# A change to a kernel

A Trainium2 kernel in raw Bass. Each change is traced through the code before it is run; then its result is given, and at the end why.

## The inputs

From the reference program:

~~~python
D_MODEL = 1024
BATCH = 1
SEQ = 256
DEPTH = 1
D_MIX = 2 * D_MODEL
ATTN_WIDTH = D_MIX // 2
SB_HEAD_DIM = 64
SB_HEADS = ATTN_WIDTH // SB_HEAD_DIM
SB_BLOCK = 128
SSD_WIDTH = D_MIX - ATTN_WIDTH
SSD_HEAD_DIM = 64
SSD_HEADS = SSD_WIDTH // SSD_HEAD_DIM
SSD_GROUPS = 2
SSD_STATE = 128
SSD_CONV_K = 4
SSD_CHUNK = 128
SSD_CONV_CH = SSD_WIDTH + 2 * SSD_GROUPS * SSD_STATE
IN_SPLITS = (ATTN_WIDTH, ATTN_WIDTH, ATTN_WIDTH, SSD_WIDTH, SSD_WIDTH,
             SSD_GROUPS * SSD_STATE, SSD_GROUPS * SSD_STATE, SSD_HEADS)
D_IN = sum(IN_SPLITS)
MEM_LEN = 256
XA_HEADS = 4
XA_HEAD_DIM = D_MODEL // XA_HEADS
D_FF = 2816
EPS = 1e-6
ATTN_HEADS = 8
ATTN_KV_HEADS = 2
ATTN_GROUP = ATTN_HEADS // ATTN_KV_HEADS
ATTN_HEAD_DIM = 64
ATTN_WIDTH_2 = ATTN_HEADS * ATTN_HEAD_DIM
KV_WIDTH = ATTN_KV_HEADS * ATTN_HEAD_DIM
WINDOW = 128
ATTN_BLOCK = 128
HGRN_HEADS = 4
HGRN_DK = 128
HGRN_DV = 128
HGRN_WIDTH = HGRN_HEADS * HGRN_DK
HGRN_V_WIDTH = HGRN_HEADS * HGRN_DV
def setup_inputs(seed=0):
    out = dict(first_inputs(seed))
    for name, value in second_inputs(seed + 1).items():
        if name != "x":
            out[name + "_2"] = value
    return out
def setup_inputs(seed=0):
    import zlib
    import numpy as np
    out = dict(_drawn_inputs(seed))
    spreads = {}
    factors = {'ffn1_pre_g': 2.783,
     'ffn1_post_g': 3.715,
     'conv_b': 3.043,
     'ssd_norm_g': 3.923,
     'attn_norm_g': 4.078,
     'mix_post_g': 3.105,
     'xa_pre_g': 3.593,
     'xa_post_g': 3.559,
     'ffn2_pre_g': 4.792,
     'ffn2_post_g': 16.88,
     'norm_mix_g_2': 5.718,
     'attn_sinks_2': 109.515,
     'hgrn_lb_logits_2': 8.0,
     'hgrn_norm_g_2': 8.0,
     'norm_ffn_g_2': 31.904,
     'norm_final_g_2': 23.091}
    for name, (base, spread) in spreads.items():
        noise = np.random.default_rng([zlib.crc32(name.encode()), seed]).standard_normal(out[name].shape)
        drawn = base * np.exp(spread * noise) if base else spread * noise
        out[name] = __import__('jax').numpy.asarray(drawn.astype(out[name].dtype))
    for name, factor in factors.items():
        out[name] = (out[name] * factor).astype(out[name].dtype)
    return out
~~~

## The kernel

This version passes the check below. Parts that the changes do not touch are left out, as marked.

~~~python
import collections
import math
from contextlib import ExitStack
import concourse.bass as bass
from concourse import mybir
F32 = mybir.dt.float32
U32 = mybir.dt.uint32
I32 = mybir.dt.int32
F32R = mybir.dt.float32r
ALU = mybir.AluOpType
ACT = mybir.ActivationFunctionType
AX = mybir.AxisListType
P = 128
D = 1024
T = 256
EPS = 1e-6
NRAW = 4
NCONV = 2
NFF = 11
# ... lines 20 to 29 left out
        self.engine, self.own, self.n, self.met, self.named = engine, own, 0, {}, {}
    def wait_ge(self, sem, value):
        if self.met.get(sem, 0) < value:
            self.met[sem] = value
            self.engine.wait_ge(sem, value)
    def mark(self, name=""):
        self.n += 1
        self.named.setdefault(name, []).append(self.n)
        return 1
    def nth(self, name, k):
        return self.named[name][k - 1] if k > 0 else 0
# ... lines 41 to 43 left out
def weight_plan(A):
    plan, first = [], {}
# ... lines 46 to 96 left out
def body(nc, ctx, A, out):
    S = Signals(nc, ctx)
    pe, act, dve = Lane(nc.tensor, S["tensor"]), Lane(nc.scalar, S["scalar"]), Lane(nc.vector, S["vector"])
    pool, sp = Lane(nc.gpsimd, None), Lane(nc.sync, None)
    plan, first = weight_plan(A)
    def sb(name, shape, dt=F32):
        return ctx.enter_context(nc.sbuf_tensor(name, shape, dt))
# ... lines 104 to 107 left out
    PG = sb("PG", [P, 160])
# ... lines 109 to 111 left out
    with ExitStack() as under:
        under.enter_context(nc.sbuf_tensor("below", [P, 4608], F32))
        W3 = under.enter_context(nc.sbuf_tensor("W3", [P, 4096], F32R))
    AR = sb("AR", [P, 14604])
# ... lines 116 to 130 stand in the diff
        smallat[0] += n
        return small[:, smallat[0] - n:smallat[0]]
    def ar(off, *shape):
        v = AR[:, off:off + math.prod(shape)]
# ... lines 135 to 139 left out
    def two(v):
        return v.rearrange("p (a b) -> p a b", a=2)
    def four(v):
        return v.rearrange("p (a b) -> p a b", a=4)
    def heads(v, n):
        return v.rearrange("p (h d) -> p h d", h=n)
    col, n_rows1 = {}, 0
# ... lines 147 to 150 left out
        col[name] = n_rows1
# ... lines 152 to 154 left out
    def pg(name, c):
        return PG[:, col[name] + c:col[name] + c + 1]
    ROWS = ("ffn1_post_g", "mix_post_g", "xa_post_g", "ffn2_post_g", "norm_ffn_g_2", "norm_final_g_2")
# ... lines 158 to 167 left out
    RB = dict.fromkeys(("ffn1", "ffn2", "mix2"), ar(13824, 256))
    RB["mix"] = ar(9472, 256)
    sg = [ar(256 * i, 256) for i in range(4)]
    sgu = [ar(1024 + 256 * i, 256) for i in range(4)]
# ... lines 172 to 222 left out
               sel=a2(2, 16), idx=a2u(16), e=a2(16), s=a2(1), r=a2(1), nb=a2(1), a=a2(16), g=a2(16), w=a2(16))
          for _ in range(3)]
# ... lines 225 to 234 stand in the diff
                                        "xa_post", "ffn2_pre", "ffn2_post", "mix2_pre", "peer", "final"))}
    PRE = {"xa": 0}
    POST = {"ffn1": 0, "mix": 1, "xa": 2, "ffn2": 3}
    TURN = {"ffn1": 0, "mix": 1, "mem": 2, "xa": 3, "ffn2": 4, "mix2": 5, "peer": 6}
# ... lines 239 to 246 stand in the diff
    WBUF += [tuple(YY[:, a:a + 8, :].rearrange("p a b -> p (a b)") for a in (b, b + 8)) for b in (16, 0)]
    W2 = [first["w_out_2"] - 1] + [first["w_out_2_rest"] - 1 + i for i in range(3)]
    WBUF += [(W3[:, 0:2048], W3[:, 2048:4096])]
    buf_of = {W2[0]: 2, W2[3]: 3, W2[1]: 4}
    in_turn = [k for k in range(NSPLIT) if k not in buf_of]
# ... lines 252 to 281 stand in the diff
        return j >= LAG and j - LAG not in V_DVE
# ... lines 283 to 289 stand in the diff
            s = ring[0]
            ring.rotate(-1)
# ... lines 292 to 301 left out
            if table == "V" and row % 16 == 15:
                unit_done[row // 16] = len(pe_no)
# ... lines 304 to 313 stand in the diff
        def ring(*banks):
            n = [0]
# ... lines 316 to 319 left out
        ball, b47, b03, b45 = ring(*range(8)), ring(4, 5, 6, 7), ring(0, 1, 2, 3), ring(5, 4)
        zb, yb, b67 = ring(0, 1, 2, 3), ring(6, 7), ring(6, 7)
        def mm(out_, lhsT, rhs, start, stop=True):
            return nc.tensor.matmul(out_, lhsT, rhs, start=start, stop=stop, skip_group_check=True)
        def mm3(out_, w, x, start, stop):
# ... lines 325 to 330 stand in the diff
            return mm(out_, x[0], w[1], False, stop)
        def wait_warm(b, n):
            pe.wait_ge(*freed[b])
            pe.wait_ge(S["const"], 13)
            for _ in range(n):
                mm(bank[b], ident, cst[:, 4:8, :].rearrange("p a b -> p (a b)"), True)
        def piece(kt, gone_by):
            k = taken[0]
            taken[0] += 1
            gone[k] = gone_by
            if k:
                pe.wait_ge(S["lo"], k + 1)
            else:
                pe.wait_ge(S["lo_first"], 1)
            return operand(k, kt)
        def operand(k, kt):
            return [x.rearrange("p (k n) -> p k n", k=kt) for x in WBUF[buf_of[k]]]
        def wcols(w, c, a, n):
            return w[0][:, c, a:a + n], w[1][:, c, a:a + n]
        def xtok(x, c, half):
            return [v[:, c, half * 128:half * 128 + 128] for v in x]
        def tile2(i, w, nt, done, n):
            for r in range(2):
                for c in range(8):
                    pe.wait_ge(S["turned"], 4 * nt + c // 2 + 1)
# ... lines 356 to 373 left out
        def wide(n, nt, banks, done, n0, evicted):
            for j in range(n):
                bb = [banks(), banks()]
# ... lines 377 to 449 left out
        def row_scale(name, b):
            at_bank["rb", name] = b
            pe.wait_ge(*freed[b])
            pe.wait_ge(S["rstd"], 2 * NORM[name + "_pre"] + 2)
            for half in range(2):
                ins = mm(bank[b][:, half * 128:half * 128 + 128], rs[:, half:half + 1].broadcast_to([P, P]), ident,
# ... lines 456 to 495 stand in the diff
            for i in range(4):
                freed[i] = (S["post_g"], 2 * POST[name] + i // 2 + 1)
        pe.wait_ge(S["const"], 6)
        pe.wait_ge(S["gain0"], 16)
        nc.tensor.transpose(bank[7][:, 0:8], AR[0:8, 0:128], ident[0:8, 0:8]).then_inc(pe.own, pe.mark("gain_t"))
        freed[7] = (S["pg"], 1)
        turn_x()
        ffn("ffn1", TURN["ffn1"])
        wait_warm(4, 1)
        nt = TURN["mix"]
        turn_raw("mix", POST["ffn1"], ball)
        for j in product(tile2, 4, nt, ball, "win", 0, lambda j: (S["q_out"], j + 1)):
            if j == 1:
                row_scale("mix", ball())
# ... lines 510 to 569 left out
        freed[i] = (S["dt_in"], 1)
# ... lines 571 to 573 left out
        for half in range(2):
# ... lines 575 to 598 left out
        freed[i] = (S["xt_out"], 5)
# ... lines 600 to 604 left out
        freed[i] = (S["da"], 1)
# ... lines 606 to 612 left out
        freed[i] = (S["cb"], 1)
# ... lines 614 to 688 left out
        for half in range(2):
# ... lines 690 to 702 left out
        for half in range(2):
# ... lines 704 to 745 left out
        for half in range(2):
# ... lines 747 to 750 left out
        freed[i] = (S["akv"], 1)
# ... lines 752 to 823 left out
        for half in range(2):
# ... lines 825 to 846 left out
        for half in range(2):
# ... lines 848 to 901 left out
        def out_half(half, jp, end, part=range(2)):
# ... lines 903 to 909 left out
        def turn_half(half):
            for q in range(2):
                i = at_bank["turn_half", half, q] = b45()
                pe.wait_ge(*freed[i])
                pe.wait_ge(S["xn"], 5 if half else q + 3)
                for r in range(4):
# ... lines 916 to 922 stand in the diff
                piece(2, ("out1", (3, 1, 2, 4)[jp]))
            if jp == 2:
# ... lines 925 to 932 left out
        def scores(i, halves, banks):
            b = at_bank["psc", i, halves[0]] = banks()
            pe.wait_ge(*freed[b])
            pe.wait_ge(S["pq"], SCORED[i, halves[0]])
            pe.wait_ge(S["keysT"], 4)
            for half in halves:
                for r in range(2):
                    c0 = half * 256 + r * 128
                    ins = mm(bank[b][:, c0:c0 + 128], qp[:, 2 * (i % 2) + r, half * 128:half * 128 + 128],
# ... lines 942 to 970 stand in the diff
            for i, w in ((0, w0), (1, w1)):
                first_query(i, 1, w, b03)
                scores(i, (1,), b03)
# ... lines 974 to 987 stand in the diff
        def item(j):
            if not on_pe(j):
# ... lines 990 to 1004 left out
        for what, n in SCHEDULE:
            if what == "query":
                query()
            if what == "tile":
                query_tile(*n)
            if what == "scores":
                scores(n, (0, 1), b03)
# ... lines 1012 to 1017 stand in the diff
    def conv(x, k, kt):
        return WBUF[buf_of[k]][x].rearrange("p (k n) -> p k n", k=kt)
    def act_program():
        cursor = [0]
        def hi():
            k = DVE_HI.stop if cursor[0] in DVE_HI else cursor[0]
            cursor[0] = k + 1
            n = load_of(k)
            v, kt = raw_view(n)
            act.wait_ge(S["raw%d" % (n % NRAW)], raw_at[n])
            if before_in_buf(k) is not None:
                act.wait_ge(pe.own, pe.nth(*gone[before_in_buf(k)]))
            nc.scalar.activation(conv(0, k, kt), v, ACT.Copy).then_inc(act.own, act.mark("hi"))
        def square(name, half, src, to, sem, n, junk=JA):
# ... lines 1032 to 1034 left out
            nc.scalar.activation(junk[:, 0:src.shape[-1]], src, ACT.Square, accum_out=to).then_inc(act.own, act.mark("ssq"))
# ... lines 1036 to 1042 left out
        def turn(name, gain, pairs=range(4)):
            q = TURN[name]
            for pr in pairs:
                b = bank[at_bank["turn", q, pr]]
                act.wait_ge(pe.own, pe.nth("tr", 4 * q + pr + 1))
                act.wait_ge(S["pg"], 1 if name == "ffn1" else 2)
# ... lines 1049 to 1053 left out
        def ffn(f):
            for i in range(NFF):
# ... lines 1056 to 1058 left out
                hi()
                if i == 0 and f == 0:
                    square("ffn1_pre", 0, H[:, 0, :], ssq[:, 0:1], S["x0"], 16)
# ... lines 1062 to 1077 stand in the diff
            nc.scalar.activation(sg[j % 4], sg[j % 4], ACT.Silu).then_inc(act.own, act.mark("silu"))
        def gated_hi(f, i, r):
            j, J = 2 * i + r, 22 * f + 2 * i + r
            act.wait_ge(S["gated"], J + 1)
            if i >= 3:
                act.wait_ge(pe.own, pe.nth("acc", 2 * (ACC["ffn2" if f else "ffn1"] + i - 3) + 2))
            nc.scalar.activation(YY[:, 4 * (i % 3) + r, :], sgu[j % 4], ACT.Copy).then_inc(act.own, act.mark("ghi"))
        nc.scalar.dma_start(H[:, 1, :], A["x"][0, P:2 * P, :]).then_inc(S["x1"], 16)
        for name, n in GAINS:
            nc.scalar.dma_start(AR[col[name]:col[name] + n, 0:128],
                                A[name][0].rearrange("(c p) -> c p", p=P)).then_inc(
                                    S["gains" if col[name] else "gain0"], 16)
        nc.scalar.dma_start(AR[0:48, 128:256], A["conv_w"][0].rearrange("k (c p) -> (k c) p", p=P)).then_inc(S["gains"], 16)
        turn("ffn1", "ffn1_pre_g", (0, 1))
        cursor[0] = 1
        act.wait_ge(S["raw0"], raw_at[0])
        nc.scalar.activation(conv(0, 0, 8)[:, 0:4, :], raw_view(0)[0][:, 0:4, :], ACT.Copy).then_inc(act.own, act.mark("hi_first"))
        nc.scalar.activation(conv(0, 0, 8)[:, 4:8, :], raw_view(0)[0][:, 4:8, :], ACT.Copy).then_inc(act.own, act.mark("hi"))
        turn("ffn1", "ffn1_pre_g", (2, 3))
        for v, name, n in ((dtb, "dt_bias", 16), (alog, "a_log", 16), (dsk, "d_skip", 16), (sink, "attn_sinks_2", 8)):
            nc.scalar.dma_start(v, A[name][0].unsqueeze(0).broadcast_to([P, n])).then_inc(S["head_rows"], 16)
        nc.scalar.dma_start(LB[:, :, :], A["hgrn_lb_logits_2"].unsqueeze(0).broadcast_to([P, 2, 512])).then_inc(S["head_rows"], 16)
        ffn(0)
        postnorm("ffn1")
        nc.scalar.dma_start(wdt, A["w_in"][0].rearrange("(c p) n -> p c n", p=P)[:, :, 5632:5648]).then_inc(S["wdt"], 16)
# ... lines 1103 to 1111 left out
        nc.scalar.activation(wdt_[0], wdt, ACT.Copy).then_inc(act.own, act.mark("wdt_hi"))
# ... lines 1113 to 1249 left out
        for half in range(2):
# ... lines 1251 to 1287 left out
        for half in range(2):
# ... lines 1289 to 1306 left out
        for half in range(2):
# ... lines 1308 to 1330 left out
        for half in range(2):
# ... lines 1332 to 1347 left out
        for jp in range(2):
            act.wait_ge(pe.own, pe.nth("ob_sum", jp + 1))
            act.wait_ge(pe.own, pe.nth("a_mm", 2))
            nc.scalar.activation(rb[jp], two(bank[2 + jp]), ACT.Ln, scale=1.0 / 128, bias=eps_c).then_inc(S["ob_ln"], 1)
# ... lines 1352 to 1354 left out
        for jp in range(2):
            act.wait_ge(S["yh_f"], jp + 1)
            nc.scalar.activation(yh[0][:, 2 * jp:2 * jp + 2, :], rb[jp], ACT.Copy).then_inc(act.own, act.mark("yh_hi"))
            hi()
        for p in range(4):
            if p:
                hi()
# ... lines 1362 to 1370 stand in the diff
                                 two(bank[at_bank["pq", i, half]][:, 0:256]), ACT.Copy).then_inc(S["pq"], 1)
        def first_scores(i, half):
            act.wait_ge(pe.own, pe.nth("psc_mm", SCORED[i, half]))
            nc.scalar.activation(SC[half][:, 2 * i:2 * i + 2, :],
                                 two(bank[at_bank["psc", i, half]][:, half * 256:half * 256 + 256]),
# ... lines 1376 to 1381 stand in the diff
        nc.scalar.activation(H[:, 0, 0:512], bank[0], ACT.Copy).then_inc(S["h2"], 1)
        turn_half(0)
        squares(0)
        def xn_out(half):
            act.wait_ge(*(S["psc"], 10) if half else (S["mg"], 2))
            act.wait_ge(S["xn"], half + 4)
            act.wait_ge(S["rstd"], 2 * NORM["peer"] + half + 1)
            nc.scalar.activation(xn_ps[half], xn2[half], ACT.Copy, scale=rs[:, half:half + 1]).then_inc(
                act.own, act.mark("xn_out"))
        xn_out(0)
# ... lines 1392 to 1397 stand in the diff
            gates(0)
            first_query(1, 0)
            first_scores(1, 0)
# ... lines 1401 to 1406 stand in the diff
            a = 2 * (i % 2)
# ... lines 1408 to 1413 stand in the diff
            nc.scalar.activation(SC[0][:, 2 * i:2 * i + 2, :], two(b[:, 0:256]), ACT.Copy, scale=rs[:, 0:1])
            nc.scalar.activation(SC[1][:, 2 * i:2 * i + 2, :], two(b[:, 256:512]), ACT.Copy,
                                 scale=rs[:, 1:2]).then_inc(S["psc"], 1)
        def gates(n):
            x = un[n % 3]
            act.wait_ge(S["best"], n + 1)
            nc.scalar.activation(x["nb"], x["best"][:, 0:1], ACT.Copy, scale=-1.0).then_inc(act.own, act.mark())
# ... lines 1421 to 1432 left out
        def item(j):
            n, kk = j // 16, j % 16
            if on_pe(j):
# ... lines 1436 to 1439 left out
                nc.scalar.activation(diag[nd % 8], ident, ACT.Copy, scale=un[m % 3]["w"][:, mk:mk + 1]).then_inc(S["diag"], 1)
# ... lines 1441 to 1450 left out
        for what, n in SCHEDULE:
# ... lines 1452 to 1461 left out
    def dve_program():
        cursor = [0]
        def lo():
            k = cursor[0]
            cursor[0] += 1
            n = load_of(k)
            v, kt = raw_view(n)
            if k in DVE_HI:
                dve.wait_ge(S["raw%d" % (n % NRAW)], raw_at[n])
                dve.wait_ge(pe.own, pe.nth(*gone[before_in_buf(k)]))
                nc.vector.tensor_copy(conv(0, k, kt), v).then_inc(dve.own, dve.mark())
                dve.wait_ge(dve.own, dve.n)
            else:
                dve.wait_ge(act.own, act.nth("hi", k + 1 - (len(DVE_HI) if k >= DVE_HI.stop else 0)))
            nc.vector.tensor_tensor(conv(1, k, kt), v, conv(0, k, kt).bitcast(F32), ALU.subtract).then_inc(S["lo"], 1)
        def mean_sq(name, half, ms, ss, n, coef=1.0):
# ... lines 1478 to 1496 left out
        def postnorm(name, row, coef):
            for half in range(2):
# ... lines 1499 to 1508 left out
                for a, sem in ((0, "post_left"), (512, "post")):
                    v = H[:, half, a:a + 512]
                    nc.vector.scalar_tensor_tensor(out=v, in0=XN[:, half, a:a + 512], scalar=rs[:, half:half + 1], in1=v,
                                                   op0=ALU.mult, op1=ALU.add).then_inc(S[sem], 1)
        def turn(name, gain, pairs=range(4)):
            q = TURN[name]
            if name != "ffn1":
                dve.wait_ge(S["pg"], 2)
            for pr in pairs:
                b = bank[at_bank["turn", q, pr]]
                dve.wait_ge(act.own, act.nth("tr_hi", 4 * q + pr + 1))
                for cc in range(2):
                    c = 2 * pr + cc
                    h_, src = XH[:, c, :].bitcast(F32), b[:, cc * 256:cc * 256 + 256]
# ... lines 1523 to 1525 left out
                    else:
                        ins = nc.vector.tensor_tensor(XL[:, c, :], src, h_, ALU.subtract)
                ins.then_inc(S["turned"], 1)
        def ffn(f):
            aside = window_bias() if f else forget_bound()
            for i in range(NFF):
# ... lines 1532 to 1570 stand in the diff
            nc.vector.tensor_tensor(YY[:, a + 2, :], sgu[j % 4], YY[:, a, :].bitcast(F32),
                                    ALU.subtract).then_inc(S["gsplit"], 1)
        def window_bias():
            dve.wait_ge(S["mask"], 5)
            for h in range(8):
                nc.vector.scalar_tensor_tensor(out=bias[:, h, :], in0=df, scalar=-(2.0 ** -(h + 1)), in1=ng,
                                               op0=ALU.mult, op1=ALU.add).then_inc(S["bias"], 1)
                if h % 2:
                    yield
        def forget_bound():
# ... lines 1581 to 1583 left out
            nc.vector.tensor_tensor(lt[:, 0:2, :], LB[:, :, :], lt[:, 2, :].unsqueeze(1).broadcast_to([P, 2, 512]),
                                    ALU.subtract).then_inc(S["lb"], 1)
            yield
            dve.wait_ge(act.own, act.nth("lb_exp", 1))
            nc.vector.tensor_tensor(lt[:, 1, :], lt[:, 0, :], lt[:, 1, :], ALU.add).then_inc(dve.own, dve.mark())
# ... lines 1589 to 1595 left out
            nc.vector.tensor_scalar(LB[:, 1, :], LB[:, 0, :], -1.0, 1.0, ALU.mult, ALU.add).then_inc(S["lb"], 1)
        dve.wait_ge(pe.own, pe.nth("gain_t", 1))
        nc.vector.tensor_copy(PG[:, 0:8], bank[7][:, 0:8]).then_inc(S["pg"], 1)
# ... lines 1599 to 1677 left out
        for half in range(2):
# ... lines 1679 to 1792 left out
        for half in range(2):
# ... lines 1794 to 1799 left out
        for half in range(2):
# ... lines 1801 to 1837 left out
        for half in range(2):
# ... lines 1839 to 1916 left out
        for half in range(2):
# ... lines 1918 to 1942 left out
        for jp in range(2):
# ... lines 1944 to 1952 left out
            nc.vector.tensor_tensor(yh[1][:, 2 * jp:2 * jp + 2, :], rb[jp], yh[0][:, 2 * jp:2 * jp + 2, :].bitcast(F32),
                                    ALU.subtract).then_inc(S["yh"], 1)
        def merge(p):
# ... lines 1956 to 1965 left out
            nc.vector.tensor_tensor(m, a, m, ALU.add).then_inc(S["mg"], 1)
        def merged_lo(p):
            g = slice(2 * p, 2 * p + 2)
            dve.wait_ge(act.own, act.nth("mg_hi", p + 1))
            nc.vector.tensor_tensor(XL[:, g, :], mt[p % 2], XH[:, g, :].bitcast(F32), ALU.subtract).then_inc(S["merged"], 1)
# ... lines 1971 to 1978 left out
        merged_lo(2)
        lo()
# ... lines 1981 to 1989 stand in the diff
            dve.wait_ge(pe.own, pe.nth("out0", 4))
            dve.wait_ge(S["h2"], nb)
            nc.vector.tensor_tensor(xn2[0][:, c], bank[nb], GB[:, 0, c], ALU.mult).then_inc(S["xn"], 1)
        turn_half(0)
        mean_sq("peer", 0, msq[:, 0:1], ssq[:, 0:1], D)
        def top16(src, v, i):
            nc.vector.max(v[:, 0:8], src).then_inc(dve.own, dve.mark())
            dve.wait_ge(dve.own, dve.n)
            nc.vector.max_index(i[:, 0:8], v[:, 0:8], src).then_inc(dve.own, dve.mark())
            dve.wait_ge(dve.own, dve.n)
            nc.vector.match_replace(src, v[:, 0:8], src, -3.0e38).then_inc(dve.own, dve.mark())
            dve.wait_ge(dve.own, dve.n)
            nc.vector.max(v[:, 8:16], src).then_inc(dve.own, dve.mark())
# ... lines 2003 to 2124 left out
        def item(j):
# ... lines 2126 to 2135 left out
            if j >= 256 and not on_pe(j):
# ... lines 2137 to 2141 left out
                nc.vector.scalar_tensor_tensor(out=H[:, 1, :], in0=spots[s], scalar=un[m % 3]["w"][:, mk:mk + 1],
                                               in1=H[:, 1, :], op0=ALU.mult, op1=ALU.add).then_inc(S["v_add"], 1)
# ... lines 2144 to 2149 left out
            if j < 256 and kk % LAG == LAG - 1:
                g = kk // LAG
                v = slice(LAG * g, LAG * g + LAG)
                dve.wait_ge(act.own, act.nth("gelu", 2 * n + g + 1))
                dve.wait_ge(dve.own, dve.nth("gate_r", n + 1))
                nc.vector.scalar_tensor_tensor(out=x["w"][:, v], in0=x["e"][:, v], scalar=x["r"], in1=x["g"][:, v],
                                               op0=ALU.mult, op1=ALU.mult).then_inc(S["w"], 1)
# ... lines 2157 to 2167 stand in the diff
        finish_last()
    def pool_program():
# ... lines 2170 to 2172 left out
        def rstd(name, half, dst, src):
            pool.wait_ge(S["const"], 15)
            pool.wait_ge(dve.own, dve.nth("msq", 2 * NORM[name] + half + 1))
            nc.gpsimd.tensor_tensor(dst, src, half_c[:, 0:1], ALU.pow).then_inc(S["rstd"], 1)
# ... lines 2177 to 2179 left out
        nc.gpsimd.memset(ident, 0.0).then_inc(S["const"], 1)
# ... lines 2181 to 2186 left out
        select(ident, 0, [[-1, P]], 1, ALU.not_equal, 1.0).then_inc(S["const"], 1)
# ... lines 2188 to 2215 left out
        for half in range(2):
# ... lines 2217 to 2249 left out
        for half in range(2):
# ... lines 2251 to 2256 left out
        for what, n in SCHEDULE:
            if what != "items":
                continue
            for j in n:
# ... lines 2261 to 2273 left out
                if j == LAG - 1:
                    rstd("peer", 1, rs[:, 1:2], msq[:, 1:2])
                if j in FINISH and FINISH[j] == 2:
                    rstd("final", 0, rs[:, 0:1], msq[:, 0:1])
        rstd("final", 1, rs[:, 1:2], msq[:, 1:2])
    def sp_program():
# ... lines 2280 to 2291 stand in the diff
                sp.wait_ge(S["lo"], (n if n <= MEM + NRAW else n - 1) - NRAW + 1)
            if type(src) is tuple:
                v = RAW[:, s, :].rearrange("p (k r q n) -> p k r q n", k=8, r=2, q=2)
                for r in range(2):
                    for q in range(2):
                        nc.sync.dma_start(v[:, :, r, q, :], src[q][:, :, 64 * r:64 * r + 64]).then_inc(S["raw%d" % s], 16)
                return
            v, _ = raw_view(n)
            nc.sync.dma_start(v, src).then_inc(S["raw%d" % s], 16)
        def row_gain(i):
            src = A[ROWS[i]] if ROWS[i] == "norm_final_g_2" else A[ROWS[i]][0]
            nc.sync.dma_start(GB[:, i % 2, :], src.unsqueeze(0).broadcast_to([P, D])).then_inc(S["row%d" % (i % 2)], 16)
# ... lines 2304 to 2308 left out
        for n in range(4, len(plan)):
            load(n)
            if n == 73:
                sp.wait_ge(S["post_g"], 2 * POST["mix"] + 2)
                row_gain(3)
            if n == 79:
                sp.wait_ge(pe.own, pe.nth("xs", 4))
                row_gain(2)
            if n == 83:
                sp.wait_ge(S["post_g"], 2 * POST["xa"] + 2)
# ... lines 2319 to 2355 left out
~~~

## The check

Each version is built for the chip and then run in the instruction-level simulator with its race detector on. The run must end, and the outputs must be finite and agree with the reference within bounds. A version can fail by a data race, a semaphore race, a deadlock, NaN or inf, wrong values, a read of memory that it has not written, or a refusal by the build. The simulator fills memory that was never written with NaN and refuses most reads of bytes that still belong to an earlier tile. The race detector takes semaphore waits and drains, with what follows from them, as order. Queue order serves between TensorE's matmuls and transposes, except in the row-tile case below; on another engine it does not order a compute instruction's write after an earlier compute instruction's read, whatever the distance. It also counts as data races, when nothing orders them, two engines on one PSUM bank and 32-partition quadrant, reads included; two matmuls from different row tiles of one tiling mode into one bank and quadrant; and two Pool instructions in which different Q7 cores both read or both write the same 16 partitions, the cores being counted from each operand's start partition. A wait on an engine's compute instruction covers its earlier compute instructions. Most reads of SBUF or PSUM bytes last written under another tensor's name are refused, padding included.

## Change 1, to the kernel above

~~~diff
--- before.py
+++ after.py
@@ -116,15 +116,16 @@
     AU = AR[:, :].bitcast(U32)
     RAW = sb("RAW", [P, NRAW, 2048])
     with ExitStack() as early:
-        YY, XH, XL = [early.enter_context(nc.sbuf_tensor(n, [P, k, T], F32R)) for n, k in (("YY", 32), ("XH", 8), ("XL", 8))]
+        YY = early.enter_context(nc.sbuf_tensor("YY", [P, 32, T], F32R))
+        XX = early.enter_context(nc.sbuf_tensor("XX", [P, 2, 8, T], F32R))
         WH, WL = [early.enter_context(nc.sbuf_tensor(n, [P, NCONV, 2048], F32R)) for n in ("WH", "WL")]
     GS = sb("GS", [P, 20, D])
     ps = ctx.enter_context(nc.psum_tensor("ps", [P, 8, 512], F32))
     bank = [ps[:, i, :] for i in range(8)]
     pair = [ps[:, 2 * i:2 * i + 2, :].rearrange("p a b -> p (a b)") for i in range(4)]
     xn_ps = (pair[3], pair[0])
-    NT = (XH[:, :, :], XL[:, :, :])
-    XF = GS[:, 8:10, :].rearrange("p a (b n) -> p (a b) n", n=T)
+    XH, XL = XX[:, 0, :, :], XX[:, 1, :, :]
+    NT = (XH, XL)
     ident, ones, negtri, negones, tri_le, tri_gt, bt_le, bt_gt = [cst[:, i, :] for i in range(8)]
     smallat = [0]
     def sm(n):
@@ -225,10 +226,11 @@
     cand = [a2(256), a2(256)]
     oh = a2(2, 16, 16)
     diag = [a2(P) for _ in range(8)]
-    spots = [GS[:, i, :] for i in (0, 1, 2, 3, 4, 5, 6, 7, 10, 11)]
-    AFTER_OUT = len(spots)
+    spots = [GS[:, i, :] for i in range(8)]
     spots += [a2(D), ar(3072, D), ar(4096, D), ar(5120, D), LB[:, :, :].rearrange("p a b -> p (a b)")]
     EARLY = len(spots)
+    spots += [GS[:, i, :] for i in range(8, 20)]
+    spots += [RAW[:, i // 2, D * (i % 2):D * (i % 2) + D] for i in range(8)]
     assert at[0] <= 14604
     SCALES = {"ffn1": 0, "mix": 1, "ffn2": 2, "mix2": 3}
     NORM = {n: i for i, n in enumerate(("ffn1_pre", "ffn1_post", "mix_pre", "mem", "ssd", "ssd1", "mix_post", "xa_pre",
@@ -239,8 +241,7 @@
     ACC = {"ffn1": 0, "w_out": 11, "wo": 19, "ffn2": 23}
     ACC_END = {"ffn1": 11, "mix": 19, "xa": 23, "ffn2": 34}
     MEM = first["mem"]
-    PQ = first["peer_q"]
-    NSPLIT = PQ - 1
+    NSPLIT = len(plan) - 1
     def load_of(k):
         return k if k < MEM else k + 1
     WBUF = [(WH[:, i, :], WL[:, i, :]) for i in range(NCONV)]
@@ -252,30 +253,25 @@
     buf_of.update({k: i % NCONV for i, k in enumerate(in_turn)})
     def before_in_buf(k):
         return next((j for j in range(k - 1, -1, -1) if buf_of[j] == buf_of[k]), None)
-    QW = [RAW[:, (PQ + i) % NRAW, :] for i in range(4)]
-    QW += [GS[:, a + 2 * buf_of[k]:a + 2 * buf_of[k] + 2, :].rearrange("p a n -> p (a n)")
-           for k in in_turn[-2:] for a in (12, 16)]
-    spots += [v[:, D * r:D * r + D] for v in QW for r in range(2)]
-    spots += [GS[:, 8, :], GS[:, 9, :]]
     DVE_HI = range(first["w_in"] + 13, first["w_in"] + 19)
     gone = {}
     at_bank = {}
     LAG = 8
-    SCHEDULE = [("query", 0), ("tile", (2, 0)), ("tile", (2, 1)), ("items", range(0, 6)), ("evict", 2), ("tile", (3, 0)),
-                ("scores", 2), ("items", range(6, 8)), ("keep", 2), ("tile", (3, 1)), ("items", range(8, 10)), ("evict", 3),
-                ("items", range(10, 11)), ("scores", 3), ("items", range(11, 13)), ("keep", 3)]
-    j = 13
-    for i in range(4, 8):
-        t = 15 + 11 * (i - 4)
+    SCHEDULE = [("query", 0), ("tile", (2, 0)), ("tile", (2, 1)), ("items", range(0, 5)), ("lo", 2), ("items", range(5, 7)),
+                ("lo", 3), ("items", range(7, 8)), ("evict", 2), ("scores", 2), ("items", range(8, 9)), ("keep", 2)]
+    j = 9
+    for i in range(3, 8):
+        t = 12 + 10 * (i - 3)
         SCHEDULE += [("items", range(j, t)), ("tile", (i, 0)), ("items", range(t, t + 2)), ("tile", (i, 1)),
                      ("items", range(t + 2, t + 4)), ("evict", i), ("items", range(t + 4, t + 5)), ("scores", i),
                      ("items", range(t + 5, t + 7)), ("keep", i)]
         j = t + 7
     SCHEDULE += [("items", range(j, 256 + LAG))]
-    OPEN = {s: (0, ("out1", 4 if s < AFTER_OUT else 1)) for s in range(EARLY)}
-    for i, j in enumerate((12, 13, 16, 20, 30, 41, 52, 63)):
-        OPEN.update({EARLY + 2 * i + r: (j, ("pq_mm", i + 3)) for r in range(2)})
-    OPEN.update({EARLY + 16 + r: (64, ("pq_mm", 10)) for r in range(2)})
+    Q = first["peer_q"] - 1
+    OPEN = {s: (0, ("out1", 4 if s < 8 else 1)) for s in range(EARLY)}
+    OPEN.update({s: (64, ("psc_mm", 10)) for s in range(EARLY, EARLY + 12)})
+    for i, j in enumerate((16, 24, 34, 44)):
+        OPEN.update({EARLY + 12 + 2 * i + r: (j, ("lo", Q + 4 + i + 1)) for r in range(2)})
     SCORED = {(i, half): (1 + i + 2 * half if i < 2 else i + 3) for i in range(8) for half in range(2)}
     V_DVE = (248, 250, 252, 254, 255)
     def on_pe(j):
@@ -283,7 +279,7 @@
     slot, slot_free, pe_no, dve_no, unit_done = {}, {}, {}, {}, {}
     fills, left, ring = [0] * len(spots), {s: OPEN[s][1] for s in OPEN}, collections.deque()
     for j in range(256 + LAG):
-        ring.extendleft(sorted((s for s in OPEN if OPEN[s][0] == j), key=lambda s: (s < AFTER_OUT, s), reverse=True))
+        ring.extendleft(sorted((s for s in OPEN if OPEN[s][0] == j), key=lambda s: (s < 8, s), reverse=True))
         for table, row in (("U", j), ("V", j - LAG)):
             if not 0 <= row < 256:
                 continue
@@ -304,10 +300,8 @@
     FINISH = {150: 0, 154: 1, 157: 2, 162: 3}
     CHOOSE = {max(1, 16 * m - 23): m for m in range(1, 16)}
     GATES = {max(5, 16 * m - 18): m for m in range(1, 16)}
-    raw_n, raw_at = [0] * NRAW, []
-    for n, src in enumerate(plan):
-        raw_n[n % NRAW] += 64 if type(src) is tuple else 16
-        raw_at.append(raw_n[n % NRAW])
+    def both(f, i, r, up):
+        return 4 * (NFF * f + i) + 2 * up + r + 1
     def pe_program():
         freed = [(S["const"], 0)] * 8
         taken = [0]
@@ -325,6 +319,9 @@
             mm(out_, w[0], x[0], start, False)
             mm(out_, w[0], x[1], False, False)
             return mm(out_, w[1], x[0], False, stop)
+        def mm2(b, w, c, start, stop):
+            mm(two(bank[b]), w[0], XX[:, :, c, :], start, False)
+            return mm(bank[b][:, 0:256], w[1], XH[:, c, :], False, stop)
         def mm3x(out_, w, x, start, stop):
             mm(out_, x[0], w[0], start, False)
             mm(out_, x[1], w[0], False, False)
@@ -456,40 +453,39 @@
                          half == 0)
             ins.then_inc(pe.own, pe.mark("rb"))
             freed[b] = (S["rb"], SCALES[name] + 1)
-        def gains():
-            pe.wait_ge(*freed[7])
+        def gains(b):
+            pe.wait_ge(*freed[b])
             pe.wait_ge(S["gains"], 16 * 11)
-            nc.tensor.transpose(bank[7][:, 0:n_rows1], AR[0:n_rows1, 0:128], ident[0:n_rows1, 0:n_rows1])
-            nc.tensor.transpose(bank[7][:, 112:160], AR[0:48, 128:256], ident[0:48, 0:48]).then_inc(pe.own, pe.mark("gain_t"))
-            freed[7] = (S["pg"], 2)
+            nc.tensor.transpose(bank[b][:, 0:n_rows1], AR[0:n_rows1, 0:128], ident[0:n_rows1, 0:n_rows1])
+            nc.tensor.transpose(bank[b][:, 112:160], AR[0:48, 128:256], ident[0:48, 0:48]).then_inc(pe.own, pe.mark("gain_t"))
+            freed[b] = (S["pg"], 2)
         def ffn(name, nt):
             f = 0 if name == "ffn1" else 1
             def down(i):
                 v = YY[:, 4 * (i % 3):4 * (i % 3) + 4, :]
                 accumulate(name, i, NFF, (v[:, 0:2, :], v[:, 2:4, :]), 0, "gsplit", 22 * f + 2 * i + 2)
             for i in range(NFF):
-                bb = [b47(), b47()]
                 for q in range(2):
                     w = piece(8, ("gate_mm", NFF * f + i + 1) if q == 0 else ("gu", 22 * f + 2 * i + 2))
                     for r in range(2):
-                        at_bank["gu", 22 * f + 2 * i + r] = bb[r]
-                        pe.wait_ge(*freed[bb[r]])
+                        b = 4 + 2 * q + r
+                        pe.wait_ge(*freed[b])
                         for c in range(8):
                             if c == 4:
                                 pe.wait_ge(S["lo"], 1)
                             pe.wait_ge(S["turned"], 4 * nt + c // 2 + 1)
-                            ins = mm3(bank[bb[r]][:, q * 256:q * 256 + 256], wcols(w, c, r * 128, 128),
-                                      (XH[:, c, :], XL[:, c, :]), c == 0, c == 7)
+                            ins = mm2(b, wcols(w, c, r * 128, 128), c, c == 0, c == 7)
+                        freed[b] = (S["halves"], both(f, i, r, q))
                         if q:
                             ins.then_inc(pe.own, pe.mark("gu"))
+                        elif r == 0:
+                            ins.then_inc(pe.own, pe.mark("gate_first"))
                         if i == 0 and q == 1 and r == 0:
-                            row_scale(name, 6)
+                            row_scale(name, 0)
                             if f == 0:
-                                gains()
+                                gains(1)
                     if q == 0:
                         ins.then_inc(pe.own, pe.mark("gate_mm"))
-                for r in range(2):
-                    freed[bb[r]] = (S["gated"], 22 * f + 2 * i + r + 1)
                 if i:
                     down(i - 1)
             down(NFF - 1)
@@ -916,7 +912,7 @@
                     ins = nc.tensor.transpose(bank[i][:, r * 128:r * 128 + 128],
                                               xn2[half][:, (4 * q + r) * 128:(4 * q + r + 1) * 128], ident)
                 ins.then_inc(pe.own, pe.mark("tr_half"))
-                freed[i] = (S["xf_dve" if q else "xf_act"], half + 1)
+                freed[i] = (S["turned"], 4 * TURN["peer"] + 2 * half + q + 1)
         add_h(0)
         for jp in range(4):
             if jp:
@@ -942,29 +938,26 @@
                              keys[:, r * 8 + i, :], True)
             ins.then_inc(pe.own, pe.mark("psc_mm"))
             freed[b] = (S["psc"], SCORED[i, halves[0]])
-        def query_w(i):
-            pe.wait_ge(S["raw%d" % ((PQ + i) % NRAW)], raw_at[PQ + i])
-            return QW[i].rearrange("p (c n) -> p c n", c=8)
         def first_query(i, half, w, banks):
             b = at_bank["pq", i, half] = banks()
             pe.wait_ge(*freed[b])
             for r in range(2):
                 for c in range(8):
-                    pe.wait_ge(S["xf_dve" if c // 4 else "xf_act"], half + 1)
-                    ins = mm(bank[b][:, r * 128:r * 128 + 128], w[:, c, r * 128:r * 128 + 128],
-                             XF[:, c, half * 128:half * 128 + 128], c == 0, c == 7)
+                    pe.wait_ge(S["turned"], 4 * TURN["peer"] + 2 * half + c // 4 + 1)
+                    ins = mm3(bank[b][:, r * 128:r * 128 + 128], wcols(w, c, r * 128, 128), xtok(NT, c, half),
+                              c == 0, c == 7)
             ins.then_inc(pe.own, pe.mark("pq_mm"))
             freed[b] = (S["pq"], SCORED[i, half])
         def query():
             b01 = ring(0, 1)
             pe.wait_ge(S["xn"], 4)
-            w0 = query_w(0)
+            w0 = piece(8, ("pq_mm", 3))
             first_query(0, 0, w0, b01)
             scores(0, (0,), b01)
             out_half(1, 2, False)
             out_half(1, 0, False)
             out_half(1, 3, True)
-            w1 = query_w(1)
+            w1 = piece(8, ("pq_mm", 4))
             first_query(1, 0, w1, b01)
             scores(1, (0,), b01)
             turn_half(1)
@@ -974,14 +967,14 @@
         asked = {}
         def query_tile(i, r):
             if r == 0:
-                asked[i] = query_w(i), b03()
+                asked[i] = piece(8, ("pq_mm", i + 3)), b03()
                 at_bank["pq", i, 0] = asked[i][1]
                 pe.wait_ge(*freed[asked[i][1]])
             w, b = asked[i]
             for c in range(8):
-                pe.wait_ge(S["xf_act"], 2)
-                pe.wait_ge(S["xf_dve"], 2)
-                ins = mm(bank[b][:, r * 256:r * 256 + 256], w[:, c, r * 128:r * 128 + 128], XF[:, c, :], c == 0, c == 7)
+                pe.wait_ge(S["turned"], 4 * TURN["peer"] + 4)
+                ins = mm3(bank[b][:, r * 256:r * 256 + 256], wcols(w, c, r * 128, 128), (XH[:, c, :], XL[:, c, :]),
+                          c == 0, c == 7)
             if r == 1:
                 ins.then_inc(pe.own, pe.mark("pq_mm"))
                 freed[b] = (S["pq"], SCORED[i, 0])
@@ -1012,6 +1005,10 @@
             if what == "items":
                 for j in n:
                     item(j)
+    raw_n, raw_at = [0] * NRAW, []
+    for n, src in enumerate(plan):
+        raw_n[n % NRAW] += 64 if type(src) is tuple else 16
+        raw_at.append(raw_n[n % NRAW])
     def raw_view(n):
         kt = 8 if type(plan[n]) is tuple else plan[n].shape[1]
         return RAW[:, n % NRAW, :].rearrange("p (k n) -> p k n", k=kt), kt
@@ -1062,16 +1059,32 @@
                     square("ffn1_pre", 1, H[:, 1, :], ssq[:, 1:2], S["x1"], 16)
                 if i == 0 and f == 1:
                     prenorm("ffn2", 2 * POST["xa"] + 1)
+                gate_part(f, i, 0)
+                gate_part(f, i, 1)
                 hi()
                 silu(f, i, 0)
+                silu(f, i, 1)
+                up_part(f, i, 0)
+                gated_hi(f, i, 0)
                 if 0 < i < NFF - 1:
                     hi()
-                gated_hi(f, i, 0)
+                up_part(f, i, 1)
                 if i == NFF - 1:
                     hi()
-                silu(f, i, 1)
                 gated_hi(f, i, 1)
             hi()
+        def gate_part(f, i, r):
+            j, J = 2 * i + r, 22 * f + 2 * i + r
+            act.wait_ge(pe.own, pe.nth("gate_mm" if r else "gate_first", NFF * f + i + 1))
+            if j >= 4:
+                act.wait_ge(S["gated"], J - 3)
+            nc.scalar.activation(sg[j % 4], bank[4 + r][:, 256:512], ACT.Copy).then_inc(act.own, act.mark("gate_part"))
+        def up_part(f, i, r):
+            j, J = 2 * i + r, 22 * f + 2 * i + r
+            act.wait_ge(pe.own, pe.nth("gu", J + 1))
+            if j >= 4:
+                act.wait_ge(S["gsplit"], J - 3)
+            nc.scalar.activation(sgu[j % 4], bank[6 + r][:, 256:512], ACT.Copy).then_inc(act.own, act.mark("up_part"))
         def silu(f, i, r):
             j, J = 2 * i + r, 22 * f + 2 * i + r
             act.wait_ge(S["gscaled"], J + 1)
@@ -1362,9 +1375,10 @@
             act.wait_ge(S["mg"], p + 1)
             nc.scalar.activation(XH[:, 2 * p:2 * p + 2, :], mt[p % 2], ACT.Copy).then_inc(act.own, act.mark("mg_hi"))
         def turn_half(half):
-            act.wait_ge(pe.own, pe.nth("tr_half", 2 * half + 1))
-            nc.scalar.activation(XF[:, 0:4, half * 128:half * 128 + 128], four(bank[at_bank["turn_half", half, 0]]),
-                                 ACT.Copy).then_inc(S["xf_act"], 1)
+            for q in range(2):
+                act.wait_ge(pe.own, pe.nth("tr_half", 2 * half + q + 1))
+                nc.scalar.activation(XH[:, 4 * q:4 * q + 4, half * 128:half * 128 + 128],
+                                     four(bank[at_bank["turn_half", half, q]]), ACT.Copy).then_inc(act.own, act.mark("tr_half"))
         def first_query(i, half):
             act.wait_ge(pe.own, pe.nth("pq_mm", SCORED[i, half]))
             nc.scalar.activation(qp[:, 2 * i:2 * i + 2, half * 128:half * 128 + 128],
@@ -1376,6 +1390,7 @@
                                  ACT.Copy, scale=rs[:, half:half + 1]).then_inc(S["psc"], 1)
         def squares(half):
             square("peer", half, H[:, half, :], ssq[:, half:half + 1], S["h2"], 2 * half + 2, ar(1024, D))
+        hi()
         act.wait_ge(pe.own, pe.nth("out0", 4))
         nc.scalar.activation(H[:, 0, 512:1024], bank[1], ACT.Copy).then_inc(S["h2"], 1)
         act.wait_ge(S["xn"], 3)
@@ -1392,6 +1407,7 @@
         def query():
             first_query(0, 0)
             first_scores(0, 0)
+            hi()
             act.wait_ge(pe.own, pe.nth("out1", 4))
             nc.scalar.activation(H[:, 1, :], pair[1], ACT.Copy).then_inc(S["h2"], 2)
             squares(1)
@@ -1401,6 +1417,7 @@
             turn_half(1)
             for i in range(2):
                 first_query(i, 1)
+                hi()
                 act.wait_ge(S["rstd"], 2 * NORM["peer"] + 2)
                 first_scores(i, 1)
         def evict(i):
@@ -1408,6 +1425,8 @@
             act.wait_ge(pe.own, pe.nth("pq_mm", SCORED[i, 0]))
             act.wait_ge(pe.own, pe.nth("psc_mm", SCORED[i - 2, 1]))
             nc.scalar.activation(qp[:, a:a + 2, :], two(bank[at_bank["pq", i, 0]]), ACT.Copy).then_inc(S["pq"], 1)
+            if i + 2 < 8:
+                hi()
         def keep(i):
             act.wait_ge(pe.own, pe.nth("psc_mm", SCORED[i, 0]))
             b = bank[at_bank["psc", i, 0]]
@@ -1532,39 +1551,40 @@
                 lo()
                 if i == 0:
                     scales("ffn2" if f else "ffn1", 0.5)
-                lo()
-                if i == 0:
+                    lo()
                     scales_out("ffn2" if f else "ffn1")
                     if f == 0:
                         dve.wait_ge(pe.own, pe.nth("gain_t", 2))
-                        nc.vector.tensor_copy(PG[:, 8:n_rows1], bank[7][:, 8:n_rows1])
-                        nc.vector.tensor_copy(PG[:, 112:160], bank[7][:, 112:160]).then_inc(S["pg"], 1)
+                        nc.vector.tensor_copy(PG[:, 8:n_rows1], bank[1][:, 8:n_rows1])
+                        nc.vector.tensor_copy(PG[:, 112:160], bank[1][:, 112:160]).then_inc(S["pg"], 1)
                 gate_scaled(f, i, 0)
-                gated(f, i, 0)
-                if i == NFF - 1:
-                    gated_lo(f, i, 0)
                 gate_scaled(f, i, 1)
                 if i:
                     lo()
-                if i < NFF - 1:
-                    gated_lo(f, i, 0)
+                gated(f, i, 0)
+                gated_lo(f, i, 0)
+                if 0 < i < NFF - 1:
+                    lo()
                 gated(f, i, 1)
+                if i == NFF - 1:
+                    lo()
                 gated_lo(f, i, 1)
                 if i:
                     next(aside, None)
             lo()
         def gate_scaled(f, i, r):
             j, J = 2 * i + r, 22 * f + 2 * i + r
-            dve.wait_ge(pe.own, pe.nth("gu", J + 1))
-            nc.vector.tensor_tensor(sg[j % 4], bank[at_bank["gu", J]][:, 0:256], RB["ffn1"],
-                                    ALU.mult).then_inc(S["gscaled"], 1)
+            dve.wait_ge(act.own, act.nth("gate_part", J + 1))
+            nc.vector.tensor_tensor(sg[j % 4], bank[4 + r][:, 0:256], sg[j % 4], ALU.add).then_inc(S["halves"], 1)
+            dve.wait_ge(S["halves"], both(f, i, r, 0))
+            nc.vector.tensor_tensor(sg[j % 4], sg[j % 4], RB["ffn1"], ALU.mult).then_inc(S["gscaled"], 1)
         def gated(f, i, r):
             j, J = 2 * i + r, 22 * f + 2 * i + r
+            dve.wait_ge(act.own, act.nth("up_part", J + 1))
+            nc.vector.tensor_tensor(sgu[j % 4], bank[6 + r][:, 0:256], sgu[j % 4], ALU.add).then_inc(S["halves"], 1)
+            dve.wait_ge(S["halves"], both(f, i, r, 1))
             dve.wait_ge(act.own, act.nth("silu", J + 1))
-            if j >= 4:
-                dve.wait_ge(act.own, act.nth("ghi", J - 3))
-            nc.vector.tensor_tensor(sgu[j % 4], bank[at_bank["gu", J]][:, 256:512], sg[j % 4],
-                                    ALU.mult).then_inc(S["gated"], 1)
+            nc.vector.tensor_tensor(sgu[j % 4], sgu[j % 4], sg[j % 4], ALU.mult).then_inc(S["gated"], 1)
         def gated_lo(f, i, r):
             j, J, a = 2 * i + r, 22 * f + 2 * i + r, 4 * (i % 3) + r
             dve.wait_ge(act.own, act.nth("ghi", J + 1))
@@ -1981,9 +2001,12 @@
         merged_lo(3)
         lo()
         def turn_half(half):
-            dve.wait_ge(pe.own, pe.nth("tr_half", 2 * half + 2))
-            nc.vector.tensor_copy(XF[:, 4:8, half * 128:half * 128 + 128],
-                                  four(bank[at_bank["turn_half", half, 1]])).then_inc(S["xf_dve"], 1)
+            for q in range(2):
+                o = slice(half * 128, half * 128 + 128)
+                dve.wait_ge(act.own, act.nth("tr_half", 2 * half + q + 1))
+                nc.vector.tensor_tensor(XL[:, 4 * q:4 * q + 4, o], four(bank[at_bank["turn_half", half, q]]),
+                                        XH[:, 4 * q:4 * q + 4, o].bitcast(F32), ALU.subtract).then_inc(S["turned"], 1)
+        lo()
         dve.wait_ge(S["row0"], 48)
         for nb in range(2):
             c = slice(512 * nb, 512 * nb + 512)
@@ -2157,11 +2180,15 @@
         for what, n in SCHEDULE:
             if what == "query" and n == 0:
                 for step, _ in enumerate(choose_first()):
+                    if step == 0:
+                        lo()
                     if step == 2:
                         mean_sq("peer", 1, msq[:, 1:2], ssq[:, 1:2], D)
                         dve.wait_ge(S["h2"], 4)
                         nc.vector.tensor_tensor(xn2[1], H[:, 1, :], GB[:, 0, :], ALU.mult).then_inc(S["xn"], 1)
                 turn_half(1)
+            if what == "lo" or what == "keep" and n + 2 < 8:
+                lo()
             if what == "items":
                 for j in n:
                     item(j)
@@ -2280,12 +2307,6 @@
         nc.sync.dma_start(H[:, 0, :], A["x"][0, 0:P, :]).then_inc(S["x0"], 16)
         def load(n):
             s, src = n % NRAW, plan[n]
-            if n >= PQ + 4:
-                i = n - PQ
-                sp.wait_ge(pe.own, pe.nth(*gone[in_turn[-2 if i < 6 else -1]]))
-                sp.wait_ge(S["raw%d" % s], raw_at[n - NRAW])
-                nc.sync.dma_start(QW[i].rearrange("p (c n) -> p c n", c=8), src).then_inc(S["raw%d" % s], 16)
-                return
             if n == MEM + NRAW:
                 sp.wait_ge(S["turned"], 4 * TURN["mem"] + 4)
             elif n >= NRAW:
~~~

### Trace

1. Hunks, in order.
 - XH and XL become views of one tensor `XX` [P,2,8,256]. `XF` goes.
 - `spots` is re-listed: GS 0-7, the AR/LB group, GS 8-19, RAW.
 - `NSPLIT = len(plan) - 1`, so the peer_q pieces pass through WH/WL. `QW` goes.
 - `SCHEDULE` and `OPEN` are renumbered. `both` is the index into semaphore `halves`.
 - `raw_n`/`raw_at` move below `pe_program`'s definition.
 - `mm2` writes 512 columns of a bank, then adds to columns 0:256.
 - `gains` takes a bank. FFN gate/up use banks 4+2q+r, `row_scale` bank 0, `gains(1)` bank 1.
 - Semaphores `xf_act`/`xf_dve` become `turned`. Queries use `mm3`.
 - ACT gains `gate_part`, `up_part` and extra `hi()` calls.
 - DVE's `ffn`, `gate_scaled`, `gated`, `turn_half` and `lo()` calls are rearranged.
 - The SP branch for `n >= PQ + 4` goes.

2. `mm2`: does it make the gate product? At c=0 it runs `mm(two(bank[b]), w[0], XX[:, :, c, :], start, False)`: 512 fp32 columns, one 2 KiB bank, which is the limit the Trainium skill's PSUM page gives. Columns 0:256 get w_hi·XH and 256:512 get w_hi·XL. Then w_lo·XH is added to 0:256, whose bits the first matmul set. DVE adds the two halves. The arithmetic holds.

3. Semaphore `halves`. DVE increments it in the order gate r=0, gate r=1, up r=0, up r=1, so for f=0, i=0 the values are 1,2,3,4. `both` gives 4·0+2·up+r+1, the same. For f=1, i=10 the last is 4·21+2+1+1 = 88, and 2·22·2 = 88. PE's next use of a bank waits for the value that `both` gives for that bank. ACT's read of columns 256:512 precedes it, because DVE waits `gate_part` before adding, and likewise `up_part`. ACT and DVE therefore never read one of these banks at once. Closed.

4. Does the FFN order of pieces stall? In ffn1, pieces are gate0=0, up0=1; for i≥1 gate=3i-1, up=3i, down(i-1)=3i+1.
 - i=0: ACT does hi 1, the gate parts, hi 2. DVE does lo 1, lo 2, `scales_out`, then `gate_scaled`.
 - i=1: ACT does hi 3, gate parts, hi 4, silu, `up_part(0)`, `gated_hi(0)`, hi 5 (which waits gu 4). DVE does lo 3, `gate_scaled` twice, lo 4, `gated(0)`, `gated_lo(0)`, lo 5, `gated(1)`. gu 4 does not need `up_part(1,1)`, so hi 5 is reached.
 - i=10: ACT does hi 30, 31, `up_part(1)`, hi 32, `gated_hi(1)`. DVE does lo 30, lo 31, `gated(0)`, `gated_lo(0)`, `gated(1)`, lo 32, `gated_lo(1)`, then lo 33.
 Count: 2+10·3+1 = 33 = 22+11. No cycle appears. Lines 1056-1058 are left out and unchanged.

5. `gate_part` is a new writer of `sg`. Which bytes does it write, and who else holds them? `sg = [ar(256 * i, 256) for i in range(4)]` and `ar` is `AR[:, off:off + ...]`, so `sg[0]` is AR columns 0:256 on all partitions. Yet the gain rows are staged there: `nc.scalar.dma_start(AR[col[name]:col[name] + n, 0:128], ...)`, and `conv_w` goes to `AR[0:48, 128:256]`. PE reads both in `gains(1)`: `nc.tensor.transpose(bank[b][:, 0:n_rows1], AR[0:n_rows1, 0:128], ...)` and `AR[0:48, 128:256]`.

6. What ordered the first write of `sg[0]` before the change? DVE wrote it in `gate_scaled(0,0,0)`, after `dve.wait_ge(pe.own, pe.nth("gain_t", 2))`. So the transposes had finished.

7. What orders it now? ACT runs `gate_part(0, 0, 0)`: `act.wait_ge(pe.own, pe.nth("gate_first", 1))`. The guard `if j >= 4` is false at j=0. Then it writes `sg[0]`. `gate_first` is marked on the last gate matmul with q=0, r=0. PE's remaining order is gate r=1, up piece 1 r=0, `row_scale(name, 0)`, then `gains(1)`. The transposes are issued after the very instruction ACT waits for, so the wait covers none of them.

8. Might another wait order them?
 - From PE to ACT: the earlier `turn("ffn1", ...)` waits only for `tr`, which PE marks before `gains`, and for `pg` 1, which is gain0's copy. The squares wait for `x0` and `x1`. `hi()` for piece 1 waits for raw data and, if its buffer has an earlier user, that user's end. A wait for `gain_t` 2 hidden in lines 1056-1058 would stand before the printed `hi()` of piece 1, on which the up matmul and hence `gains` depend, so it would hang instead.
 - From ACT to PE: if `gains` waited on `gate_part`, the read would be ordered but the data already lost. It waits for `freed[1]` and `S["gains"]`, 16·11. `lo` for piece 1 follows `hi` of piece 1, which ACT does before `gate_part`. `rstd` follows the squares, also before it.
 So nothing orders ACT's write against PE's read. `gate_part(0,0,0)` also waits for no `gains` semaphore, so the gain DMAs that count on `gains`, and the `conv_w` DMA, into the same AR columns are unordered with it on the lines shown.

9. Effect: gate r=1, the up matmuls and the rstd wait lie between, so ACT's copy would probably come first and the transposes would pick up w_hi·XL sums in place of gains. That would also give wrong values, but the race detector stands ahead of the comparison.

10. The other `sg`/`sgu` reuse. At J=4, `gate_part` waits `gated` ≥ 1, the reader of J=0's `sg[0]`; `up_part` waits `gsplit` ≥ 1, after `gated_lo` and `ghi`. `sgu[0]` begins at AR column 1024, clear of the staged rows. Closed.

11. Tail. Printed `hi()` calls: one before out0, one in `query`, two in the loop of `range(2)`, four in `evict` 2-5, eight in all for eight peer_q pieces. `lo()`: one after `merged_lo(3)`'s, one at step 0, two "lo" entries, four at `keep` 2-5, also eight. `evict(2)`'s `hi` reuses peer piece 2's buffer, gone at pq_mm 5 = SCORED[2,0]. In the loop, piece 2's `hi` follows pq_mm 3. `turn_half(1)` rewrites XH only after out1. The RAW spots rest on peer_q's plan index mod 4, in left-out lines; no verdict from that.

12. Weighing: the FFN sums, `halves` and piece counts hold. The fault is ACT's first `gate_part` writing AR 0:256 while PE's gain transposes still have to read it. It occurs in ffn1's first trip on every schedule, ahead of any later effect. The forecast is a data race in SBUF.

Verdict before the run: it fails with a data race (chance of passing: 4 in 100).

### Result

The version failed with a data race.

~~~text
RaceCondition: Single-core race (core 0)
WRITE(AR) without proper synchronization with prior op WRITE(AR) that updates gains to 16, but this WRITE only waited on gains >= 0. The prior op is SDMA packets on HWDGE queue of Activation (qActDynamicHW) engines 0,1,2,3,4,5,6,7 (#2 on engine 0).
Prior Instruction I-7546 : ACT DMACopy out=[dt.float32@AR_set+116832:[[14604, 8], [1, 128]]] in=[dt.float32@in_mix_pre_g_dram_set:[[128, 8], [1, 128]]] queue=qActDynamicHW mode=Copy oob_is_err=True cce_op=AluOpType.bypass single_packet=False ant_dge_precooked=True  update:S[gains]+=16
Current Instruction I-7586 : ACT Activation wait:S[tensor]>=6 out=[dt.float32@AR_set:[[14604, 128], [1, 256]]] in=[dt.float32@ps_set+2304:[[4096, 128], [1, 256]], 0, 1, 0] func=ActivationFunctionType.Copy  update:S[scalar]++1
  F
~~~

## Trying a fix

Steps 5 to 8 found this. I-7546 is the `mix_pre_g` gain DMA into AR rows 8 to 15; I-7586 is `gate_part(0, 0, 0)`, whose `tensor`>=6 is `gate_first`. Waiting for the second `gain_t` covers both the transposes and, through their `gains` wait, every staging DMA.

~~~diff
--- before.py
+++ after.py
@@ -1079,4 +1079,6 @@
             if j >= 4:
                 act.wait_ge(S["gated"], J - 3)
+            if J == 0:
+                act.wait_ge(pe.own, pe.nth("gain_t", 2))
             nc.scalar.activation(sg[j % 4], bank[4 + r][:, 256:512], ACT.Copy).then_inc(act.own, act.mark("gate_part"))
         def up_part(f, i, r):
~~~

PE reaches the second `gain_t` after the up product of r=0 and `row_scale`. These need `hi` of piece 1 and both squares, which ACT does before `gate_part`, so the printed lines show no cycle. Banks 0 and 1 do not depend on `gate_part` either. What remains is a second fault later on, most likely in the RAW `spots`, whose slots rest on a plan index in left-out lines. Chance of passing: 73 in 100.

The patched version passed the check.

The pass confirms that the missing order was the fault; the patched version was not run on a chip. The wait cures it, bound to `J == 0`, the one trip with staged rows. ACT's first gate copy gives up its overlap with the first up product, `row_scale` and the transposes. "every staging DMA" is not all through `gains`: the first gain DMA counts on `"gain0"`, which PE awaits separately.

## Why change 1 failed

A new first writer of reused bytes must be ordered after the transfers that filled them and after their last reader. The bytes are shared because `sg[0]` is AR columns 0 to 255, where the gain rows and `conv_w` are staged. Before the change DVE made that first write, behind its wait for the second `gain_t`, and so inherited PE's waits for the transfers.

A chip is at risk too: the Trainium skill's DMA page gives the completion semaphore as the ordering, and in the failing version no printed line makes ACT wait on `gains` before `gate_part(0, 0, 0)`, directly or through another engine.

The trace in hindsight. Steps 5 to 8 decided it. Step 8 already named the unordered DMAs, the pair reported; steps 9 and 12 put forward the transpose read instead, a second unordered pair on the same bytes, which the message does not name. The result settles that left-out lines 1056-1058 hold no saving wait. The patched version's pass settles for the simulator step 11's RAW spots, left open there on left-out lines.

To carry over. When a change moves the first write of a scratch buffer to another engine or to an earlier point, list everything staged in those bytes earlier, DMAs included, and check that the new write is ordered, by its own engine's waits or through another engine's, after both their landing and their last reader, as the old write was.
